# A change to a kernel

A Trainium2 kernel in raw Bass. Each change is traced through the code before it is run; then its result is given, and at the end why.

## The inputs

From the reference program:

~~~python
D_MODEL = 1024
BATCH = 1
SEQ = 256
DEPTH = 2
CHUNK = 64
N_A_LAYERS = max(1, DEPTH // 2)
N_B_LAYERS = DEPTH - N_A_LAYERS
N_HEADS = 16
HEAD_DIM = D_MODEL // N_HEADS
Q_BLOCK = 128
CONV_K = 31
N_EXPERTS = 16
N_GROUPS = 4
EXPERTS_PER_GROUP = N_EXPERTS // N_GROUPS
TOP_K = 2
D_EXPERT = D_MODEL
MOE_BLOCK = 256
ALPHA = (2.0 * DEPTH) ** 0.25
BETA = (8.0 * DEPTH) ** -0.25
LN_EPS = 1e-5
kernel_name = "yoco_conformer_fox_grouped_moe_deepnorm"
_drawn_inputs = setup_inputs
def setup_inputs(seed: int = 0) -> dict:
    key = jax.random.key(seed)
    ks = jax.random.split(key, 32)
    D, H, F, E = D_MODEL, N_HEADS, D_EXPERT, N_EXPERTS
    f32 = jnp.float32
    def nrm(i, shape, scale):
        return jax.random.normal(ks[i], shape, f32) * scale
    w_kvf = jnp.concatenate([
        nrm(20, (D, D), D ** -0.5),
        nrm(21, (D, D), BETA * D ** -0.5),
        nrm(22, (D, H), 0.1 * D ** -0.5)], axis=1)
    return {
        "x": nrm(0, (BATCH, SEQ, D), 1.0),
        "c": nrm(1, (BATCH, D), 1.0),
        "w_ada": nrm(2, (DEPTH, D, 6 * D), 0.1 * D ** -0.5),
        "b_ada": nrm(3, (DEPTH, 6 * D), 0.01),
        "ln_mix_g": 1.0 + nrm(4, (DEPTH, D), 0.02),
        "ln_mix_b": nrm(5, (DEPTH, D), 0.02),
        "ln_ffn_g": 1.0 + nrm(6, (DEPTH, D), 0.02),
        "ln_ffn_b": nrm(7, (DEPTH, D), 0.02),
        "w_pw1": nrm(8, (N_A_LAYERS, D, 2 * D), D ** -0.5),
        "b_pw1": nrm(9, (N_A_LAYERS, 2 * D), 0.01),
        "w_dw": nrm(10, (N_A_LAYERS, CONV_K, 1, D), CONV_K ** -0.5),
        "b_dw": nrm(11, (N_A_LAYERS, D), 0.01),
        "conv_ln_g": 1.0 + nrm(12, (N_A_LAYERS, D), 0.02),
        "conv_ln_b": nrm(13, (N_A_LAYERS, D), 0.02),
        "w_pw2": nrm(14, (N_A_LAYERS, D, D), BETA * D ** -0.5),
        "b_pw2": nrm(15, (N_A_LAYERS, D), 0.01),
        "w_ada_kv": nrm(16, (D, 2 * D), 0.1 * D ** -0.5),
        "b_ada_kv": nrm(17, (2 * D,), 0.01),
        "w_kvf": w_kvf,
        "b_f": 1.0 + 4.0 * jax.random.uniform(ks[23], (H,), f32),
        "w_q": nrm(24, (N_B_LAYERS, D, D), D ** -0.5),
        "w_o": nrm(25, (N_B_LAYERS, D, D), BETA * D ** -0.5),
        "router_w": nrm(26, (D, E), D ** -0.5),
        "router_b": nrm(27, (E,), 0.01),
        "w_gate": nrm(28, (DEPTH, E, D, F), D ** -0.5),
        "w_up": nrm(29, (DEPTH, E, D, F), D ** -0.5),
        "w_down": nrm(30, (DEPTH, E, F, D), BETA * F ** -0.5),
    }
def setup_inputs(seed=0):
    import zlib
    import numpy as np
    out = dict(_drawn_inputs(seed))
    spreads = {}
    factors = {'b_pw1': 3.617, 'conv_ln_g': 3.615, 'b_ada_kv': 4.046}
    for name, (base, spread) in spreads.items():
        noise = np.random.default_rng([zlib.crc32(name.encode()), seed]).standard_normal(out[name].shape)
        drawn = base * np.exp(spread * noise) if base else spread * noise
        out[name] = __import__('jax').numpy.asarray(drawn.astype(out[name].dtype))
    for name, factor in factors.items():
        out[name] = (out[name] * factor).astype(out[name].dtype)
    return out
~~~

## The kernel

This version passes the check below. Parts that the changes do not touch are left out, as marked.

~~~python
import collections
import math
from contextlib import ExitStack
import concourse.bass as bass
from concourse import mybir
F32 = mybir.dt.float32
I32 = mybir.dt.int32
ALU = mybir.AluOpType
ACT = mybir.ActivationFunctionType
AX = mybir.AxisListType
P = 128
# ... lines 12 to 17 stand in the diff
def trunk_kernel(nc, x, c, w_ada, b_ada, ln_mix_g, ln_mix_b, ln_ffn_g, ln_ffn_b,
                 w_pw1, b_pw1, w_dw, b_dw, conv_ln_g, conv_ln_b, w_pw2, b_pw2,
                 w_ada_kv, b_ada_kv, w_kvf, b_f, w_q, w_o,
                 router_w, router_b, w_gate, w_up, w_down, out):
    DEPTH, E, D, F = w_gate.shape
    SEQ = x.shape[1]
# ... lines 24 to 27 left out
    TT = SEQ // P
    KD = D // P
    KH = KD // 2
    HALF = D // 2
    PAD = TAPS - 1
# ... lines 33 to 38 stand in the diff
    FOURS = (TAPS + 3) // 4
    SHIFTED = SEQ + 4 * (FOURS - 1)
    ADA_G = 4
# ... lines 42 to 48 left out
    L_MOE0 = L_ADA1_G0 + ADA_G
# ... lines 50 to 54 left out
    L_WO = L_ADA1_G2 + ADA_G
    L_MOE1 = L_WO + 2
    LOADS = L_MOE1 + 6 * E
    EXTRA = 1
    home, earlier, visit, opens = [], [], [], {}
    waiting, last_in, visits = collections.deque(range(RING)), {}, collections.Counter()
    for i in range(LOADS):
# ... lines 62 to 66 left out
        if l is None:
            waiting = collections.deque(s for s in waiting if s < RING)
        s = waiting.popleft()
        waiting.append(s)
        home.append(s)
        earlier.append(None if i in opens else last_in.get(s))
        last_in[s] = i
        visits[s] += 1
        visit.append(visits[s])
    def halves(w):
        return w.rearrange("(h k p) f -> h p k f", h=2, p=P)
    def long_halves(w):
        return w.rearrange("(h p k) f -> h p k f", h=2, p=P)
    wide_ada = [[w_ada[l, :, g * 2048:(g + 1) * 2048].rearrange("(p j k) f -> j p k f", j=ADA_G, k=2)
                 for g in range(3)] for l in range(DEPTH)]
# ... lines 82 to 86 left out
    wv_h = long_halves(w_kvf[:, D:2 * D])
    wq_h = long_halves(w_q[0])
# ... lines 89 to 95 stand in the diff
            return ctx.enter_context(nc.sbuf_tensor(name, shape, dt))
        def sem(name):
            return ctx.enter_context(nc.semaphore(name))
        def slot(index):
            return ring[:, home[index], :] if home[index] < RING else spare
        ring = sb("ring", [P, RING, KH * D])
        xs = sb("xs", [P, TT, D])
        hs = sb("hs", [P, TT, D])
        work = sb("work", [P, 7168 + KD * SEQ])
# ... lines 105 to 115 left out
        ident = sb("ident", [P, P])
        before = sb("before", [P, P])
        upto = sb("upto", [P, P])
# ... lines 119 to 125 stand in the diff
        eps = sb("eps", [P, 1])
# ... lines 127 to 133 left out
        r_sel = sb("r_sel", [P, TT, E])
        r_gs = sb("r_gs", [P, TT, GROUPS])
# ... lines 136 to 160 stand in the diff
        U = part(KD * (SEQ + PAD + 1), to="p (k t) -> p k t", k=KD)
        CV = part(KD * SEQ, to="p (k t) -> p k t", k=KD)
        colrows = part(D)
        brow = part(D)
        SG = part(2 * SEQ, to="p (b t) -> p b t", b=2)
        crstd = part(SEQ)
        taps4 = CV[:, KD - 1, :].rearrange("p (g k m) -> p g k m", g=4, k=KD)
        at[0] = 0
# ... lines 169 to 174 left out
        nfc = part(SEQ)
        hflat = hs[:, :, :].rearrange("p t d -> p (t d)")
        PR = hflat[:, 0:1152].rearrange("p (b n) -> p b n", b=3)
        PRT = hflat[:, 1152:1920].rearrange("p (b n) -> p b n", b=2)
        at[0] = 3 * KD * SEQ
# ... lines 180 to 194 stand in the diff
        colrows_in = sem("colrows_in")
        c_in = sem("c_in")
        mods_zeroed = sem("mods_zeroed")
# ... lines 198 to 201 left out
        rows_in = [sem(f"rows_in{l}") for l in range(DEPTH)]
        x_done = sem("x_done")
        out_done = sem("out_done")
        dchain = sem("dchain")
# ... lines 206 to 241 left out
        pos_done = sem("pos_done")
        routed = sem("routed")
        G_built = sem("G_built")
        GW_built = sem("GW_built")
        X_summed = sem("X_summed")
# ... lines 247 to 253 stand in the diff
        hh_turned = sem("hh_turned")
# ... lines 255 to 261 stand in the diff
        k_copied = sem("k_copied")
# ... lines 263 to 293 left out
            return tile[:, (n % SHIFTS) * SHIFTED:(n % SHIFTS + 1) * SHIFTED]
# ... lines 295 to 306 stand in the diff
            def load(index, source):
                if index in opens:
                    sp.wait_ge(logits_done, opens[index] + 1)
                elif earlier[index] is not None:
                    sp.wait_ge(half_free, earlier[index] + 1)
                where = slot(index)
# ... lines 313 to 319 stand in the diff
                    load(index + j, w[j])
            def load_pair(index, w):
                for h in range(2):
                    load(index + h, w[h])
            def load_experts(index, l):
# ... lines 325 to 328 left out
            sp.dma_start(cact[:, :], c.rearrange("o (p k) -> (o p) k", p=P)).then_inc(c_in, 16)
# ... lines 330 to 345 left out
        def _(pool):
# ... lines 347 to 349 left out
            pool.memset(ident[:, :], 0.0).then_inc(consts, 1)
            pool.memset(before[:, :], 1.0).then_inc(consts, 1)
            pool.memset(upto[:, :], 1.0).then_inc(consts, 1)
            pool.memset(cmask[:, :], 0.0).then_inc(consts, 1)
            pool.memset(ones[:, :], 1.0).then_inc(consts, 1)
# ... lines 355 to 366 stand in the diff
                               pattern=[[1, P]], channel_multiplier=-1).then_inc(consts, 1)
            pool.affine_select(out=upto[:, :], in_=upto[:, :], compare_op=ALU.is_ge, fill=0.0, base=0,
# ... lines 369 to 375 stand in the diff
            pool.memset(plus1[64:P, 1:2], 0.0).then_inc(consts, 1)
            pool.wait_ge(consts, CONSTS - 4)
            for s in range(4):
                pool.tensor_copy(lane[32 * s:32 * s + 32, :], ident[32 * s:32 * s + 32, 32 * s:32 * s + 32]).then_inc(consts, 1)
            pool.wait_ge(consts, CONSTS)
# ... lines 381 to 383 left out
            pool.dma_start(rbias[:, :], router_b.rearrange("(o e) -> o e", o=1).to_broadcast([P, E])).then_inc(router_in, 16)
# ... lines 385 to 390 left out
            for i, f in enumerate(CONV_PE):
                if i >= 2:
                    pool.wait_ge(shift_used, 4 * (i - 1))
                for q in range(4):
                    last = pool.tensor_tensor(stacks(i)[:, q], lane[:, :].unsqueeze(1).to_broadcast([P, FOURS, 32]),
                                              taps4[:, q, f, :].unsqueeze(2).to_broadcast([P, FOURS, 32]), ALU.mult)
                last.then_inc(stack_ready, 1)
# ... lines 398 to 403 stand in the diff
                for q in range(4):
                    src = w.rearrange("(g q n) -> q g n", g=n, q=4)[q:q + 1]
                    act.dma_start(tile[32 * q:32 * q + 1, :, :], src).then_inc(signal, 16)
# ... lines 407 to 410 left out
            for r, w in ((0, w_dw[0, :, 0, :]), (ROW_BA, b_pw1.rearrange("o (r d) -> (o r) d", r=2)), (ROW_BDW, b_dw),
                         (ROW_LNG, conv_ln_g), (ROW_LNB, conv_ln_b)):
                act.dma_start(colrows[r:r + w.shape[0], :], w).then_inc(colrows_in, 16)
            act.wait_ge(c_in, 16)
            act.activation(cact[:, :], cact[:, :], ACT.Silu).then_inc(c_acted, 1)
# ... lines 416 to 421 left out
            def copy_hT():
                for b in (0, 2):
                    act.wait_ge(h_turned, 4 * turned[0] + b + 1)
                    act.activation(hT[:, 2 * b:2 * b + 2, :], PS[:, b, :].rearrange("p (k t) -> p k t", k=2),
                                   ACT.Copy).then_inc(hT_copied, 1)
                turned[0] += 1
            norms = [0]
            def layer_norm_root():
                l, of_moe = divmod(norms[0] // TT, 2)
                if of_moe:
                    act.wait_ge(sums_done, STRIPS * (l + 1))
                else:
# ... lines 434 to 440 stand in the diff
                for t in range(TT):
# ... lines 442 to 444 left out
            def moe(l):
# ... lines 446 to 491 stand in the diff
            for f in range(KD):
# ... lines 493 to 497 left out
            def take_shifted(n):
# ... lines 499 to 501 left out
                act.activation(shifted(n), PS[:, 1 + n % 3, 0:SHIFTED], ACT.Copy).then_inc(shift_copied, 1)
# ... lines 503 to 513 left out
            for k in range(KD):
                act.wait_ge(cen_ready, k + 1)
                act.activation(hflat[:, k * SEQ:(k + 1) * SEQ], CV[:, k, :], ACT.Square).then_inc(sq_ready, 1)
# ... lines 517 to 564 left out
        def _(pe):
# ... lines 566 to 666 left out
            def moe(index, l):
# ... lines 668 to 681 left out
                pe.wait_ge(sel_ready, l + 1)
# ... lines 683 to 832 stand in the diff
            pe.wait_ge(c_spread, 1)
# ... lines 834 to 1013 left out
        def _(dve):
            chain = [0]
            def link(ins):
                chain[0] += 1
                ins.then_inc(dchain, 1)
                dve.wait_ge(dchain, chain[0])
# ... lines 1020 to 1098 left out
            def moe(l):
# ... lines 1100 to 1103 left out
                dve.tensor_tensor(r_ex[:, :, :], r_p[:, :, :], r_s[:, :].unsqueeze(2).to_broadcast([P, TT, E]),
                                  ALU.subtract).then_inc(lmax_ready, 1)
# ... lines 1106 to 1119 left out
                link(dve.tensor_scalar(r_gs[:, :, :], r_gr[:, :, :], 1.0, None, ALU.is_lt))
                gb = r_gs[:, :, :].rearrange("p t g -> p (t g)").unsqueeze(2).to_broadcast([P, 2 * GROUPS, PER])
                dve.tensor_tensor(selg, selg, gb, ALU.mult).then_inc(sel_ready, 1)
                link(dve.tensor_tensor(wg, wg, gb, ALU.mult))
# ... lines 1124 to 1203 stand in the diff
            link(dve.memset(U[:, :, PAD + SEQ:PAD + SEQ + 1], 0.0))
            dve.wait_ge(consts, CONSTS)
            dve.wait_ge(c_acted, 1)
            dve.tensor_copy(crep[:, :, :], cact[:, :].unsqueeze(2).to_broadcast([P, KD, 32])).then_inc(c_spread, 1)
# ... lines 1208 to 1221 left out
            for step, f, *taps in DVE_STEPS:
                if step == "u":
                    dve.wait_ge(sig_ready, f + 1)
                    dve.scalar_tensor_tensor(out=U[:, f, PAD:PAD + SEQ], in0=PS[:, f, 0:SEQ],
                                             scalar=colv[:, f, ROW_BA:ROW_BA + 1], in1=SG[:, f % 2, :],
                                             op0=ALU.add, op1=ALU.mult).then_inc(u_ready, 1)
                    continue
                first, count = taps
                first = (first,) if isinstance(first, int) else first
                for i in range(count):
                    for fc, j0 in zip(f, first):
                        j = j0 + i
                        if j == 0:
                            dve.wait_ge(u_ready, fc + 1)
                            ins = dve.tensor_scalar(CV[:, fc, :], U[:, fc, 0:SEQ], colv[:, fc, 0:1],
                                                    colv[:, fc, ROW_BDW:ROW_BDW + 1], ALU.mult, ALU.add)
                        else:
                            dve.wait_ge(dchain, tap_done[fc])
                            ins = dve.scalar_tensor_tensor(out=CV[:, fc, :], in0=U[:, fc, j:j + SEQ],
# ... lines 1241 to 1320 left out
def kernel(**inputs):
# ... lines 1322 to 1331 left out
    shape = arrays["in_x_dram"].shape
# ... lines 1333 to 1336 left out
~~~

## The check

Each version is built for the chip and then run in the instruction-level simulator with its race detector on. The run must end, and the outputs must be finite and agree with the reference within bounds. A version can fail by a data race, a semaphore race, a deadlock, NaN or inf, wrong values, a read of memory that it has not written, or a refusal by the build. The simulator fills memory that was never written with NaN and refuses most reads of bytes that still belong to an earlier tile.

## Change 1, to the kernel above

~~~diff
--- before.py
+++ after.py
@@ -12,6 +12,7 @@
 BANK = 512
 SLOTS = 32
 STRIPS = 4
+MOST_BLOCKS = 32
 RING = 8
 MASKED = -1e30
 LN_EPS = 1e-5
@@ -33,6 +34,7 @@
     ALPHA = (2.0 * DEPTH) ** 0.25
     assert (D, F, TT, HD, E, DEPTH) == (1024, 1024, 2, 64, GROUPS * PER, 2)
     QUART = D // STRIPS
+    NC = QUART // P
     assert HALF == BANK and SLOTS * STRIPS == P
     ROW_BA, ROW_BB, ROW_BDW, ROW_LNG, ROW_LNB = range(TAPS, TAPS + 5)
     NROWS = TAPS + 5
@@ -89,7 +91,7 @@
     wo_h = halves(w_o[0])
     gate_h = w_gate.rearrange("l e (h p k) f -> (l e) h p k f", h=2, p=P)
     up_h = w_up.rearrange("l e (h p k) f -> (l e) h p k f", h=2, p=P)
-    down_h = w_down.rearrange("l e (h q p c) f -> (l e) h p q c f", h=2, q=2, c=2)
+    down_h = w_down.rearrange("l e (h q p c) f -> (l e) h p q c f", h=2, p=P, c=NC)
     ctx = ExitStack()
     with ctx:
         def sb(name, shape, dt=F32):
@@ -119,7 +121,9 @@
         ones = sb("ones", [P, P])
         ones_d = sb("ones_d", [P, P])
         lane = sb("lane", [P, 32])
-        slot1 = sb("slot1", [P, SEQ + SLOTS])
+        slots = sb("slots", [P, SLOTS])
+        limits = sb("limits", [P, SEQ // SLOTS])
+        ahead = sb("ahead", [P, E, E])
         cmask = sb("cmask", [P, P])
         plus1 = sb("plus1", [P, 3])
         later = sb("later", [P, 2 * GROUPS, PER])
@@ -136,25 +140,31 @@
         r_gc = sb("r_gc", [P, TT, GROUPS])
         r_gr = sb("r_gr", [P, TT, GROUPS])
         r_w = sb("r_w", [P, TT, E])
-        r_pos = sb("r_pos", [P, TT, E + 1])
-        r_wn = sb("r_wn", [P, TT, E + 1])
+        r_pos = sb("r_pos", [P, TT, E])
+        r_wn = sb("r_wn", [P, TT, E])
         r_s = sb("r_s", [P, TT])
-        r_over = sb("r_over", [1, E, SEQ // SLOTS])
-        r_n = sb("r_n", [1, E])
-        blocks_i = sb("blocks_i", [1, E], I32)
+        r_n = sb("r_n", [P, E])
+        r_start = sb("r_start", [P, E])
+        r_all = sb("r_all", [P, 1])
+        place = [sb(f"place{i}", [P, TT]) for i in range(2)]
+        share = [sb(f"share{i}", [P, TT]) for i in range(2)]
+        blocks_i = sb("blocks_i", [1, E + 1], I32)
         at = [0]
         def part(n, **kw):
             a = work[:, at[0]:at[0] + n]
             at[0] += n
             return a.rearrange(kw["to"], **{k: v for k, v in kw.items() if k != "to"}) if kw else a
         Xg = part(QUART)
-        XT = [part(QUART, to="p (c s) -> p c s", c=2) for _ in range(2)]
-        hh = [part(QUART) for _ in range(2)]
-        hhT = [part(QUART, to="p (c s) -> p c s", c=2) for _ in range(2)]
-        yb = [part(QUART) for _ in range(2)]
+        XT = part(QUART, to="p (c s) -> p c s", c=NC)
+        hh = part(QUART)
+        hhT = part(QUART, to="p (c s) -> p c s", c=NC)
+        yb = part(QUART)
         G = part(TT * SLOTS, to="p (t s) -> p t s", t=TT)
-        GW = part(TT * P, to="p (t r s) -> p t r s", t=TT, r=STRIPS)
-        GWT = [part(SEQ) for _ in range(2)]
+        GW = [part(TT * P, to="p (t r s) -> p t r s", t=TT, r=STRIPS) for _ in range(2)]
+        GWT = part(SEQ)
+        r_over = part(E * SEQ // SLOTS, to="p (e m) -> p e m", e=E)
+        r_before = part(E * E, to="p (e f) -> p e f", e=E)
+        r_hit = part(TT * E, to="p (t e) -> p t e", t=TT)
         assert at[0] <= 7168 + KD * SEQ - EXTRA * KH * D
         spare = work[:, 7168 + KD * SEQ - KH * D:7168 + KD * SEQ]
         at[0] = 0
@@ -180,15 +190,11 @@
         ltok, fq, rmax, nmax, rsum, rinv = (part(TT * HEADS, to="p (t h) -> p t h", t=TT) for _ in range(6))
         PS = ctx.enter_context(nc.psum_tensor("PS", [P, 8, BANK], F32))
         B_GATE, B_UP, B_Y, B_M = 4, 5, 6, 7
-        X_BANK = 6
-        Kind = collections.namedtuple("Kind", "tile gate up hh gw down")
-        def left(bank):
-            return PS[:, bank, 0:QUART]
-        def right(bank):
-            return PS[:, bank, QUART:2 * QUART]
-        ALONE = Kind(1, left(4), left(5), left(7), left(7), left(5))
-        FIRST = Kind(0, left(4), right(4), left(7), left(5), left(7))
-        SECOND = Kind(1, left(5), right(5), left(4), left(7), left(5))
+        gate_ps, up_ps, X_ps, XT_ps = (PS[:, b, 0:QUART] for b in (4, 5, 6, 7))
+        hhT_ps, y_ps, GWT_ps = gate_ps, up_ps, PS[:, 6, 0:SEQ]
+        def sums(t, s):
+            at = QUART * (STRIPS * t + s) if STRIPS == 2 else BANK * s + QUART * t
+            return PS[:, at // BANK, at % BANK:at % BANK + QUART]
         landed = [sem(f"landed{i}") for i in range(RING + EXTRA)]
         half_free = sem("half_free")
         consts = sem("consts")
@@ -247,7 +253,9 @@
         X_copied = sem("X_copied")
         X_turned = sem("X_turned")
         XT_copied = sem("XT_copied")
+        gate_half = sem("gate_half")
         gate_done = sem("gate_done")
+        up_half = sem("up_half")
         up_done = sem("up_done")
         sil_ready = sem("sil_ready")
         hh_ready = sem("hh_ready")
@@ -255,7 +263,11 @@
         hhT_copied = sem("hhT_copied")
         GW_turned = sem("GW_turned")
         GWT_copied = sem("GWT_copied")
+        down_half = sem("down_half")
         down_done = sem("down_done")
+        none_pending = sem("none_pending")
+        counted = sem("counted")
+        weighed = sem("weighed")
         sums_done = sem("sums_done")
         yb_copied = sem("yb_copied")
         k_done = sem("k_done")
@@ -295,12 +307,13 @@
         def stacks(i):
             tile = hs[:, :, :].rearrange("p t d -> p (t d)")
             return tile[:, (i % 2) * D:(i % 2 + 1) * D].rearrange("p (g m c) -> p g m c", g=4, c=32)
-        CONSTS = 21
+        CONSTS = 26
         COLROWS = 16 * 5
         LATER = 16 * 9
         ROUTER = 16 * 6
         ROWS = 16 * 4
         SPREADS0 = 10
+        COUNTED, WEIGHED = 6, 5
         block = ctx.enter_context(nc.Block())
         @block.sync
         def _(sp):
@@ -313,7 +326,7 @@
                 if len(source.shape) == 3:
                     where = where.rearrange("p (k f) -> p k f", k=source.shape[1])
                 else:
-                    where = where.rearrange("p (q c f) -> p q c f", q=2, c=2)
+                    where = where.rearrange("p (q c f) -> p q c f", q=source.shape[1], c=NC)
                 sp.dma_start(where, source).then_inc(landed[home[index]], 16)
             def load_wide(index, w):
                 for j in range(ADA_G):
@@ -355,12 +368,15 @@
             pool.memset(ones_d[:, :], 1.0 / D).then_inc(consts, 1)
             pool.memset(plus1[:, :], 1.0).then_inc(consts, 1)
             pool.memset(eps[:, :], LN_EPS).then_inc(consts, 1)
-            slot1i = hflat[:, 0:SEQ + SLOTS].bitcast(I32)
-            pool.iota(slot1i, [[1, SEQ + SLOTS]], base=1 - SLOTS, channel_multiplier=0).then_inc(consts, 1)
+            slots_i = hflat[:, 0:SLOTS].bitcast(I32)
+            pool.iota(slots_i, [[1, SLOTS]], base=1, channel_multiplier=0).then_inc(consts, 1)
+            limits_i = hflat[:, SLOTS:SLOTS + SEQ // SLOTS].bitcast(I32)
+            pool.iota(limits_i, [[SLOTS, SEQ // SLOTS]], base=0, channel_multiplier=0).then_inc(consts, 1)
+            pool.memset(ahead[:, :, :], float(SLOTS)).then_inc(consts, 1)
             for v in range(PER):
                 last = pool.memset(later[:, :, v:v + 1], float(PER - 1 - v))
             last.then_inc(consts, 1)
-            pool.wait_ge(consts, 10)
+            pool.wait_ge(consts, 12)
             pool.affine_select(out=ident[:, :], in_=ident[:, :], compare_op=ALU.not_equal, fill=1.0, base=0,
                                pattern=[[1, P]], channel_multiplier=-1).then_inc(consts, 1)
             pool.affine_select(out=before[:, :], in_=before[:, :], compare_op=ALU.is_gt, fill=0.0, base=0,
@@ -369,7 +385,12 @@
                                pattern=[[1, P]], channel_multiplier=-1).then_inc(consts, 1)
             pool.affine_select(out=cmask[:, :], in_=cmask[:, :], compare_op=ALU.is_ge, fill=MASKED, base=0,
                                pattern=[[-1, P]], channel_multiplier=1).then_inc(consts, 1)
-            pool.tensor_copy(slot1[:, :], slot1i).then_inc(consts, 1)
+            pool.tensor_copy(slots[:, :], slots_i).then_inc(consts, 1)
+            pool.tensor_copy(limits[:, :], limits_i).then_inc(consts, 1)
+            pool.affine_select(out=ahead[:, :, :], in_=ahead[:, :, :], compare_op=ALU.is_gt, fill=0.0, base=0,
+                               pattern=[[1, E], [-1, E]], channel_multiplier=0).then_inc(consts, 1)
+            pool.wait_ge(consts, CONSTS - 7)
+            pool.memset(limits[:, 0:1], -1.0).then_inc(consts, 1)
             pool.wait_ge(consts, CONSTS - 6)
             pool.memset(plus1[0:64, 0:1], 0.0).then_inc(consts, 1)
             pool.wait_ge(consts, CONSTS - 5)
@@ -398,6 +419,19 @@
             pool.wait_ge(spread_used, SPREADS0)
             for r, w in enumerate((ln_mix_g, ln_mix_b, ln_ffn_g, ln_ffn_b)):
                 pool.dma_start(lnrows[32 * r:32 * r + 1, :], w[1:2, :]).then_inc(rows_in[1], 16)
+            def pass_tiles_on(l):
+                pool.wait_ge(routed, l + 1)
+                for e in range(E):
+                    blocks = pool.value_load(blocks_i[0:1, e:e + 1], min_val=1, max_val=SEQ // SLOTS)
+                    pool.reg_add(n_pool, n_pool, blocks)
+                    n = pool.snap(n_pool)
+                    for used in (gate_half, gate_done, up_half, up_done, down_half, down_done):
+                        pool.wait_ge(used, n)
+                        pool.sem_inc(half_free, 1)
+            n_pool = ctx.enter_context(pool.register("blocks_pool"))
+            pool.reg_mov(n_pool, 0)
+            for l in range(DEPTH):
+                pass_tiles_on(l)
         @block.scalar
         def _(act):
             def load_bias(tile, w, n, signal):
@@ -434,7 +468,10 @@
                     act.wait_ge(y_ready, l + 1)
                 for t in range(TT):
                     if of_moe:
-                        y, dst = PS[:, 0:STRIPS, QUART * t:QUART * (t + 1)], hs[:, t, :].rearrange("p (b n) -> p b n", b=STRIPS)
+                        if STRIPS == 4:
+                            y, dst = PS[:, 0:STRIPS, QUART * t:QUART * (t + 1)], hs[:, t, :].rearrange("p (b n) -> p b n", b=STRIPS)
+                        else:
+                            y, dst = PS[:, 2 * t:2 * t + 2, :].rearrange("p b n -> p (b n)"), hs[:, t, :]
                     else:
                         y, dst = PS[:, 2 * t:2 * t + 2, :].rearrange("p b n -> p (b n)"), hs[:, t, :]
                     act.activation(dst, y, ACT.Copy).then_inc(y_read, 1)
@@ -446,46 +483,22 @@
                 act.wait_ge(lmax_ready, l + 1)
                 act.activation(r_ex[:, :, :], r_ex[:, :, :], ACT.Exp).then_inc(lexp_ready, 1)
                 def take_x(n):
-                    act.wait_ge(X_summed, n)
-                    act.activation(Xg, PS[:, X_BANK, 0:QUART], ACT.Copy).then_inc(X_copied, 1)
-                def silu(n, kind):
+                    act.wait_ge(X_summed, n + l)
+                    act.activation(Xg, X_ps, ACT.Copy).then_inc(X_copied, 1)
+                def block_of(n):
                     act.wait_ge(gate_done, n)
-                    act.activation(hh[kind.tile], kind.gate, ACT.Silu).then_inc(sil_ready, 1)
-                def take_hhT(n, kind):
+                    act.activation(hh, gate_ps, ACT.Silu).then_inc(sil_ready, 1)
+                    take_x(n + 1)
                     act.wait_ge(hh_turned, n)
-                    act.activation(hhT[kind.tile].rearrange("p c s -> p (c s)"), kind.hh, ACT.Copy).then_inc(hhT_copied, 1)
-                def take_y(n, kind):
+                    act.activation(hhT.rearrange("p c s -> p (c s)"), hhT_ps, ACT.Copy).then_inc(hhT_copied, 1)
                     act.wait_ge(down_done, n)
-                    act.activation(yb[kind.tile], kind.down, ACT.Copy).then_inc(yb_copied, 1)
-                def alone(n, more):
-                    silu(n, ALONE)
-                    if more:
-                        take_x(n + 1)
-                    take_hhT(n, ALONE)
-                    take_y(n, ALONE)
-                    act.reg_add(n_act, n_act, 1)
-                def pair(n, more):
-                    take_x(n + 1)
-                    silu(n, FIRST)
-                    silu(n + 1, SECOND)
-                    if more:
-                        take_x(n + 2)
-                    take_hhT(n, FIRST)
-                    take_hhT(n + 1, SECOND)
-                    take_y(n, FIRST)
-                    take_y(n + 1, SECOND)
-                    act.reg_add(n_act, n_act, 2)
+                    act.activation(yb, y_ps, ACT.Copy).then_inc(yb_copied, 1)
                 act.wait_ge(routed, l + 1)
                 take_x(act.snap(n_act) + 1)
-                for e in range(E):
-                    blocks = act.value_load(blocks_i[0:1, e:e + 1], min_val=1, max_val=SEQ // SLOTS)
-                    with act.If(blocks < 2):
-                        alone(act.snap(n_act) + 1, e < E - 1)
-                    with act.If(blocks > 1):
-                        with act.If(blocks > 2):
-                            with act.Fori(0, blocks - 2):
-                                alone(act.snap(n_act) + 1, True)
-                        pair(act.snap(n_act) + 1, e < E - 1)
+                blocks = act.value_load(blocks_i[0:1, E:E + 1], min_val=E, max_val=MOST_BLOCKS)
+                with act.Fori(0, blocks):
+                    block_of(act.snap(n_act) + 1)
+                    act.reg_add(n_act, n_act, 1)
             n_act = ctx.enter_context(act.register("blocks_act"))
             act.reg_mov(n_act, 0)
             copy_hT()
@@ -683,150 +696,85 @@
                 pe.matmul(PS[:, B_UP, 0:E], before[:, :], r_sel[:, 0, :], start=True, stop=True)
                 pe.matmul(PS[:, B_UP, E:2 * E], ones[:, :], r_sel[:, 0, :], start=True, stop=False)
                 pe.matmul(PS[:, B_UP, E:2 * E], before[:, :], r_sel[:, 1, :], start=False, stop=True)
-                pe.matmul(PS[0:1, B_M, 0:E], ones[:, 0:1], r_sel[:, 0, :], start=True, stop=False)
-                pe.matmul(PS[0:1, B_M, 0:E], ones[:, 0:1], r_sel[:, 1, :], start=False,
-                          stop=True).then_inc(pos_done, 1)
+                pe.matmul(PS[:, B_M, 0:E], ones[:, :], r_sel[:, 0, :], start=True, stop=False)
+                pe.matmul(PS[:, B_M, 0:E], ones[:, :], r_sel[:, 1, :], start=False, stop=True).then_inc(pos_done, 1)
                 if l == 0:
                     for j in range(ADA_G // 2, ADA_G):
                         ada_load(L_ADA1_G0, j, B_Y)
                 if l == 0:
                     zero_sums()
                     pe.wait_ge(ada_added, 5)
-                def leave(ins, gone):
-                    if gone:
-                        ins.then_inc(half_free, gone)
-                def sum_x(n, gone=0):
-                    pe.wait_ge(G_built, n)
+                def sum_x(n):
+                    pe.wait_ge(G_built, n + l)
                     for t in range(TT):
                         for q in range(STRIPS):
-                            last = pe.matmul(PS[SLOTS * q:SLOTS * (q + 1), X_BANK, 0:QUART], G[:, t, :],
+                            last = pe.matmul(X_ps[SLOTS * q:SLOTS * (q + 1), :], G[:, t, :],
                                              hs[:, t, q * QUART:(q + 1) * QUART], start=(t == 0),
                                              stop=(t == TT - 1), tile_position=(0, SLOTS * q),
                                              skip_group_check=True)
-                            if t == q == 0:
-                                leave(last, gone)
                     last.then_inc(X_summed, 1)
                 def turn_x(n):
-                    pe.wait_ge(X_copied, n)
-                    for cc in range(2):
-                        last = pe.transpose(PS[:, X_BANK, QUART + cc * P:QUART + (cc + 1) * P],
-                                            Xg[:, cc * P:(cc + 1) * P], ident[:, :])
+                    pe.wait_ge(X_copied, n + l)
+                    for cc in range(NC):
+                        last = pe.transpose(XT_ps[:, cc * P:(cc + 1) * P], Xg[:, cc * P:(cc + 1) * P], ident[:, :])
                     last.then_inc(X_turned, 1)
-                def strips(load, h, rows, dst, gone=0, signal=None):
+                def strips(load, h, rows, dst, signal):
                     arrived(load + h)
                     for kk in range(KH):
-                        q, cc = 2 * h + kk // 2, kk % 2
+                        q, cc = divmod(KH * h + kk, NC)
                         for s in range(STRIPS):
                             last = pe.matmul(dst[SLOTS * s:SLOTS * (s + 1), :], rows[:, cc, SLOTS * q:SLOTS * (q + 1)],
                                              quarter(load + h, kk, KH)[:, QUART * s:QUART * (s + 1)],
                                              start=(h == 0 and kk == 0), stop=(h == 1 and kk == KH - 1),
                                              tile_position=(0, SLOTS * s), skip_group_check=True)
-                            if kk == s == 0:
-                                leave(last, gone)
-                    if signal is not None:
-                        last.then_inc(signal, 1)
-                def turn_hh(n, kind, gone=0):
+                    last.then_inc(signal, 1)
+                def turn_hh(n):
                     pe.wait_ge(hh_ready, n)
-                    columns = hh[kind.tile].rearrange("s (p c) -> s c p", c=2)
-                    for cc in range(2):
-                        last = pe.transpose(kind.hh[:, cc * P:(cc + 1) * P], columns[:, cc, :], ident[:, :])
-                        if cc == 0:
-                            leave(last, gone)
+                    columns = hh.rearrange("s (p c) -> s c p", c=NC)
+                    for cc in range(NC):
+                        last = pe.transpose(hhT_ps[:, cc * P:(cc + 1) * P], columns[:, cc, :], ident[:, :])
                     last.then_inc(hh_turned, 1)
-                def turn_gw(n, kind, gone=0):
+                def turn_gw(n):
                     pe.wait_ge(GW_built, n)
                     for t in range(TT):
-                        last = pe.transpose(kind.gw[:, t * P:(t + 1) * P],
-                                            GW[:, t, :, :].rearrange("p r s -> p (r s)"), ident[:, :])
-                        if t == 0:
-                            leave(last, gone)
+                        last = pe.transpose(GWT_ps[:, t * P:(t + 1) * P],
+                                            GW[0][:, t, :, :].rearrange("p r s -> p (r s)"), ident[:, :])
                     last.then_inc(GW_turned, 1)
-                def combine(n, kind, closes=False):
+                def combine(n, closes=False):
                     pe.wait_ge(yb_copied, n)
                     pe.wait_ge(GWT_copied, n)
                     for t in range(TT):
                         for s in range(STRIPS):
-                            last = pe.matmul(PS[:, s, QUART * t:QUART * (t + 1)],
-                                      GWT[kind.tile][SLOTS * s:SLOTS * (s + 1), t * P:(t + 1) * P],
-                                      yb[kind.tile][SLOTS * s:SLOTS * (s + 1), :], start=False,
+                            last = pe.matmul(sums(t, s),
+                                      GWT[SLOTS * s:SLOTS * (s + 1), t * P:(t + 1) * P],
+                                      yb[SLOTS * s:SLOTS * (s + 1), :], start=False,
                                       stop=(closes and t == TT - 1), tile_position=(SLOTS * s, 0),
                                       skip_group_check=True)
                             if closes and t == TT - 1:
                                 last.then_inc(sums_done, 1)
-                def open_gate(n, load):
-                    pe.wait_ge(XT_copied, n)
-                    strips(load, 0, XT[0], ALONE.gate)
-                def alone(n, load, frees, more, pending):
-                    if pending:
-                        combine(n - 1, ALONE)
-                    strips(load, 1, XT[0], ALONE.gate, signal=gate_done)
-                    strips(load + 2, 0, XT[0], ALONE.up, gone=2 * frees)
-                    strips(load + 2, 1, XT[0], ALONE.up, gone=frees, signal=up_done)
-                    if more:
-                        sum_x(n + 1, gone=frees)
-                        turn_hh(n, ALONE)
-                        turn_x(n + 1)
-                    else:
-                        turn_hh(n, ALONE, gone=frees)
+                def block_of(n, load):
+                    pe.wait_ge(XT_copied, n + l)
+                    strips(load, 0, XT, gate_ps, gate_half)
+                    combine(n)
+                    strips(load, 1, XT, gate_ps, gate_done)
+                    strips(load + 2, 0, XT, up_ps, up_half)
+                    strips(load + 2, 1, XT, up_ps, up_done)
+                    sum_x(n + 1)
+                    turn_hh(n)
+                    turn_x(n + 1)
+                    turn_gw(n)
                     pe.wait_ge(hhT_copied, n)
-                    strips(load + 4, 0, hhT[1], ALONE.down)
-                    strips(load + 4, 1, hhT[1], ALONE.down, gone=frees, signal=down_done)
-                    turn_gw(n, ALONE, gone=frees)
-                    pe.reg_add(n_pe, n_pe, 1)
-                def pair(n, load, more, pending):
-                    sum_x(n + 1)
-                    if pending:
-                        combine(n - 1, ALONE)
-                    turn_x(n + 1)
-                    strips(load, 1, XT[0], FIRST.gate, signal=gate_done)
-                    pe.wait_ge(XT_copied, n + 1)
-                    strips(load, 0, XT[1], SECOND.gate)
-                    strips(load, 1, XT[1], SECOND.gate, signal=gate_done)
-                    pe.wait_ge(sil_ready, n)
-                    strips(load + 2, 0, XT[0], FIRST.up, gone=2)
-                    pe.wait_ge(sil_ready, n + 1)
-                    strips(load + 2, 0, XT[1], SECOND.up)
-                    strips(load + 2, 1, XT[0], FIRST.up, gone=1, signal=up_done)
-                    strips(load + 2, 1, XT[1], SECOND.up, signal=up_done)
-                    if more:
-                        sum_x(n + 2, gone=1)
-                        turn_hh(n, FIRST)
-                    else:
-                        turn_hh(n, FIRST, gone=1)
-                    turn_hh(n + 1, SECOND)
-                    if more:
-                        turn_x(n + 2)
-                    turn_gw(n, FIRST)
-                    pe.wait_ge(hhT_copied, n)
-                    strips(load + 4, 0, hhT[0], FIRST.down)
-                    pe.wait_ge(hhT_copied, n + 1)
-                    pe.wait_ge(GWT_copied, n)
-                    strips(load + 4, 0, hhT[1], SECOND.down)
-                    strips(load + 4, 1, hhT[0], FIRST.down, gone=1, signal=down_done)
-                    strips(load + 4, 1, hhT[1], SECOND.down, signal=down_done)
-                    pe.wait_ge(yb_copied, n)
-                    turn_gw(n + 1, SECOND, gone=1)
-                    combine(n, FIRST)
-                    pe.reg_add(n_pe, n_pe, 2)
+                    strips(load + 4, 0, hhT, y_ps, down_half)
+                    strips(load + 4, 1, hhT, y_ps, down_done)
                 pe.wait_ge(routed, l + 1)
-                first = pe.snap(n_pe) + 1
-                sum_x(first)
-                turn_x(first)
+                sum_x(pe.snap(n_pe) + 1)
+                turn_x(pe.snap(n_pe) + 1)
                 for e in range(E):
-                    load, more, pending = index + 6 * e, e < E - 1, e > 0
                     blocks = pe.value_load(blocks_i[0:1, e:e + 1], min_val=1, max_val=SEQ // SLOTS)
-                    open_gate(pe.snap(n_pe) + 1, load)
-                    with pe.If(blocks < 2):
-                        alone(pe.snap(n_pe) + 1, load, 1, more, pending)
-                    with pe.If(blocks > 1):
-                        with pe.If(blocks > 2):
-                            with pe.Fori(0, blocks - 2):
-                                alone(pe.snap(n_pe) + 1, load, 0, True, pending)
-                                if not pending:
-                                    combine(pe.snap(n_pe), ALONE)
-                                open_gate(pe.snap(n_pe) + 1, load)
-                        pair(pe.snap(n_pe) + 1, load, more, pending)
-                combine(pe.snap(n_pe), ALONE, closes=True)
+                    with pe.Fori(0, blocks):
+                        block_of(pe.snap(n_pe) + 1, index + 6 * e)
+                        pe.reg_add(n_pe, n_pe, 1)
+                combine(pe.snap(n_pe) + 1, closes=True)
             n_pe = ctx.enter_context(pe.register("blocks_pe"))
             pe.reg_mov(n_pe, 0)
             pe.wait_ge(consts, CONSTS)
@@ -1124,80 +1072,84 @@
                 link(dve.tensor_reduce(r_s[:, :], r_w[:, :, :], AX.X, ALU.add))
                 link(dve.reciprocal(r_s[:, :], r_s[:, :]))
                 link(dve.tensor_tensor(r_wn[:, :, 0:E], r_w[:, :, :], r_s[:, :].unsqueeze(2).to_broadcast([P, TT, E]), ALU.mult))
+                dve.memset(GWT, 0.0).then_inc(none_pending, 1)
+                if l == 0:
+                    dve.memset(yb, 0.0).then_inc(none_pending, 1)
+                dve.wait_ge(none_pending, 2 + l)
+                if l == 0:
+                    dve.sem_inc(yb_copied, 1)
+                    dve.sem_inc(GWT_copied, 1)
                 dve.wait_ge(pos_done, l + 1)
                 dve.wait_ge(sel_ready, l + 1)
-                link(dve.scalar_tensor_tensor(out=r_pos[:, :, 0:E],
-                                              in0=PS[:, B_UP, 0:TT * E].rearrange("p (t e) -> p t e", t=TT),
-                                              scalar=1.0, in1=r_sel[:, :, :], op0=ALU.add, op1=ALU.mult))
-                cnt = PS[0:1, B_M, 0:E]
-                NB = SEQ // SLOTS
-                limits = slot1[0:1, SLOTS - 1:SLOTS - 1 + SEQ].rearrange("o (m s) -> o m s", s=SLOTS)[:, :, 0]
-                link(dve.tensor_tensor(r_over[:, :, :], cnt.unsqueeze(2).to_broadcast([1, E, NB]),
-                                       limits.unsqueeze(1).to_broadcast([1, E, NB]), ALU.is_gt))
+                link(dve.tensor_tensor(r_over[:, :, :], PS[:, B_M, 0:E].unsqueeze(2).to_broadcast([P, E, SEQ // SLOTS]),
+                                       limits[:, :].unsqueeze(1).to_broadcast([P, E, SEQ // SLOTS]), ALU.is_gt))
                 link(dve.tensor_reduce(r_n[:, :], r_over[:, :, :], AX.X, ALU.add))
-                link(dve.tensor_scalar(blocks_i[:, :], r_n[:, :], 1.0, None, ALU.max))
+                dve.tensor_copy(blocks_i[:, 0:E], r_n[0:1, :]).then_inc(counted, 1)
+                dve.tensor_reduce(r_all[:, :], r_n[:, :], AX.X, ALU.add).then_inc(counted, 1)
+                link(dve.tensor_tensor(r_before[:, :, :], ahead[:, :, :],
+                                       r_n[:, :].unsqueeze(1).to_broadcast([P, E, E]), ALU.mult))
+                link(dve.tensor_reduce(r_start[:, :], r_before[:, :, :], AX.X, ALU.add))
+                link(dve.scalar_tensor_tensor(out=r_pos[:, :, :],
+                                              in0=PS[:, B_UP, 0:TT * E].rearrange("p (t e) -> p t e", t=TT), scalar=1.0,
+                                              in1=r_start[:, :].unsqueeze(1).to_broadcast([P, TT, E]),
+                                              op0=ALU.add, op1=ALU.add))
+                link(dve.tensor_tensor(r_pos[:, :, :], r_pos[:, :, :], r_sel[:, :, :], ALU.mult))
+                dve.tensor_reduce(place[0][:, :], r_pos[:, :, :], AX.X, ALU.max).then_inc(counted, 1)
+                dve.tensor_reduce(place[1][:, :], r_pos[:, :, :], AX.X, ALU.add).then_inc(counted, 1)
+                dve.wait_ge(counted, COUNTED * l + 4)
+                dve.tensor_copy(blocks_i[:, E:E + 1], r_all[0:1, :]).then_inc(counted, 1)
+                dve.tensor_tensor(place[1][:, :], place[1][:, :], place[0][:, :], ALU.subtract).then_inc(counted, 1)
+                dve.wait_ge(counted, COUNTED * (l + 1))
                 dve.sem_inc(routed, 1)
+                def build_G():
+                    for t in range(TT):
+                        last = dve.tensor_scalar(G[:, t, :], slots[:, :], place[0][:, t:t + 1], None, ALU.is_equal)
+                    link(last)
+                    for t in range(TT):
+                        last = dve.scalar_tensor_tensor(out=G[:, t, :], in0=slots[:, :], scalar=place[1][:, t:t + 1],
+                                                        in1=G[:, t, :], op0=ALU.is_equal, op1=ALU.add)
+                    last.then_inc(G_built, 1)
+                def build_GW():
+                    every = slots[:, :].unsqueeze(1).to_broadcast([P, STRIPS, SLOTS])
+                    for i in range(2):
+                        for t in range(TT):
+                            last = dve.tensor_scalar(GW[i][:, t, :, :], every, place[i][:, t:t + 1], share[i][:, t:t + 1],
+                                                     ALU.is_equal, ALU.mult)
+                    link(last)
+                    dve.tensor_tensor(GW[0], GW[0], GW[1], ALU.add).then_inc(GW_built, 1)
+                def take_xT(n):
+                    dve.wait_ge(X_turned, n + l)
+                    dve.tensor_copy(XT.rearrange("p c s -> p (c s)"), XT_ps).then_inc(XT_copied, 1)
+                def block_of(n):
+                    build_GW()
+                    for i in range(2):
+                        last = dve.tensor_scalar(place[i][:, :], place[i][:, :], float(SLOTS), None, ALU.subtract)
+                    link(last)
+                    build_G()
+                    dve.wait_ge(up_done, n)
+                    dve.wait_ge(sil_ready, n)
+                    dve.tensor_tensor(hh, hh, up_ps, ALU.mult).then_inc(hh_ready, 1)
+                    take_xT(n + 1)
+                    dve.wait_ge(GW_turned, n)
+                    dve.tensor_copy(GWT, GWT_ps).then_inc(GWT_copied, 1)
+                build_G()
                 if l == 0:
                     add_ada(modv[1], 0, B_Y)
-                def slots_of(end_slot):
-                    return slot1[:, bass.ds(end_slot, SLOTS)]
-                def build_G(e, end_slot):
-                    for t in range(TT):
-                        last = dve.tensor_scalar(G[:, t, :], slots_of(end_slot), r_pos[:, t, e:e + 1], None,
-                                                 ALU.is_equal)
-                    last.then_inc(G_built, 1)
-                def build_GW(e, end_slot):
-                    slots = slots_of(end_slot).unsqueeze(1).to_broadcast([P, STRIPS, SLOTS])
-                    for t in range(TT):
-                        last = dve.tensor_scalar(GW[:, t, :, :], slots, r_pos[:, t, e:e + 1],
-                                                 r_wn[:, t, e:e + 1], ALU.is_equal, ALU.mult)
-                    last.then_inc(GW_built, 1)
-                def take_xT(n, second):
-                    dve.wait_ge(X_turned, n)
-                    dve.tensor_copy(XT[second].rearrange("p c s -> p (c s)"), PS[:, X_BANK, QUART:2 * QUART]).then_inc(XT_copied, 1)
-                def times_up(n, kind):
-                    dve.wait_ge(up_done, n)
-                    dve.wait_ge(sil_ready, n)
-                    dve.tensor_tensor(hh[kind.tile], hh[kind.tile], kind.up, ALU.mult).then_inc(hh_ready, 1)
-                def take_weights(n, kind):
-                    dve.wait_ge(GW_turned, n)
-                    dve.tensor_copy(GWT[kind.tile], kind.gw).then_inc(GWT_copied, 1)
-                def alone(n, e, slot_end, next_e, next_end):
-                    build_GW(e, slot_end)
-                    if next_e is not None:
-                        build_G(next_e, next_end)
-                    times_up(n, ALONE)
-                    if next_e is not None:
-                        take_xT(n + 1, 0)
-                    take_weights(n, ALONE)
+                dve.tensor_tensor(r_hit[:, :, :], r_pos[:, :, :],
+                                  place[0][:, :].unsqueeze(2).to_broadcast([P, TT, E]), ALU.is_equal).then_inc(weighed, 1)
+                dve.wait_ge(weighed, WEIGHED * l + 1)
+                dve.tensor_tensor(r_hit[:, :, :], r_hit[:, :, :], r_wn[:, :, :], ALU.mult).then_inc(weighed, 1)
+                dve.wait_ge(weighed, WEIGHED * l + 2)
+                dve.tensor_reduce(share[0][:, :], r_hit[:, :, :], AX.X, ALU.add).then_inc(weighed, 1)
+                dve.tensor_tensor(r_wn[:, :, :], r_wn[:, :, :], r_hit[:, :, :], ALU.subtract).then_inc(weighed, 1)
+                dve.wait_ge(weighed, WEIGHED * l + 4)
+                dve.tensor_reduce(share[1][:, :], r_wn[:, :, :], AX.X, ALU.add).then_inc(weighed, 1)
+                dve.wait_ge(weighed, WEIGHED * (l + 1))
+                take_xT(dve.snap(n_dve) + 1)
+                blocks = dve.value_load(blocks_i[0:1, E:E + 1], min_val=E, max_val=MOST_BLOCKS)
+                with dve.Fori(0, blocks):
+                    block_of(dve.snap(n_dve) + 1)
                     dve.reg_add(n_dve, n_dve, 1)
-                def pair(n, e, slot_end, next_e):
-                    build_G(e, slot_end)
-                    build_GW(e, slot_end - SLOTS)
-                    take_xT(n + 1, 1)
-                    if next_e is not None:
-                        build_G(next_e, SLOTS)
-                    times_up(n, FIRST)
-                    times_up(n + 1, SECOND)
-                    if next_e is not None:
-                        take_xT(n + 2, 0)
-                    take_weights(n, FIRST)
-                    build_GW(e, slot_end)
-                    take_weights(n + 1, SECOND)
-                    dve.reg_add(n_dve, n_dve, 2)
-                dve.wait_ge(routed, l + 1)
-                build_G(0, SLOTS)
-                take_xT(dve.snap(n_dve) + 1, 0)
-                for e in range(E):
-                    next_e = e + 1 if e < E - 1 else None
-                    blocks = dve.value_load(blocks_i[0:1, e:e + 1], min_val=1, max_val=SEQ // SLOTS)
-                    with dve.If(blocks < 2):
-                        alone(dve.snap(n_dve) + 1, e, SLOTS, next_e, SLOTS)
-                    with dve.If(blocks > 1):
-                        with dve.If(blocks > 2):
-                            with dve.Fori(0, blocks - 2) as j:
-                                alone(dve.snap(n_dve) + 1, e, (j + 1) * SLOTS, e, (j + 2) * SLOTS)
-                        pair(dve.snap(n_dve) + 1, e, blocks * SLOTS, next_e)
             n_dve = ctx.enter_context(dve.register("blocks_dve"))
             dve.reg_mov(n_dve, 0)
             dve.memset(U[:, :, 0:PAD], 0.0)
~~~

### Trace

1. Hunks in order.
- Constants: `MOST_BLOCKS = 32`, and `NC = QUART // P` = 2. The `down_h` pattern is restated with `p=P, c=NC`.
- SBUF: `slot1` gives way to `slots`, `limits`, `ahead`. `r_n` and `r_start` span 128 partitions, `place` and `share` are new, and `blocks_i` gains a total at column E. `r_over` moves into `work`, beside the new `r_before` and `r_hit`. `XT`, `hh`, `hhT`, `yb`, `GWT` become single; `GW` becomes double.
- PSUM: gate/hhT in bank 4, up/y in 5, X/GWT in 6, XT in 7, sums in 0-3.
- Semaphores: `gate_half`, `up_half`, `down_half`, `none_pending`, `counted`, `weighed`; `CONSTS` becomes 26.
- Sync: the down tile view takes q from the source.
- Pool: new constants, then `pass_tiles_on`, which increments `half_free`.
- Scalar, PE, DVE: pairs and branches give way to one `block_of` loop over all blocks.

2. Constants. Five memsets, `ones_d`, `plus1`, `eps` make 8; two iotas 10; `ahead` 11; `later` 12, matching `wait_ge(consts, 12)`. Four selects, two copies and the `ahead` select bring 19 = `CONSTS - 7`. The `limits[:, 0:1]` memset gives 20, the `plus1` memsets 21 and 22 = `CONSTS - 4`, and four `lane` copies 26. Every threshold agrees.

3. Layouts. `down_h` has q = 1024/(2·128·2) = 2, as before. In `strips`, `divmod(KH * h + kk, NC)` gives (0,0), (0,1), (1,0), (1,1) for h=0 and (2,0)..(3,1) for h=1: the old pairs. `sums(t, s)` starts at 512s + 256t, so row tile s has bank s to itself.

4. Block numbering. `limits` is -1, 32, 64, .. 224, so a count of 0 gives one block, 32 gives one, 33 two. `ahead[e,f]` keeps 32 where e - f > 0, hence `r_start[e]` is 32 times the earlier blocks. Can the total exceed 32? With 512 assignments and z empty experts it is at most z + (512 + 31(16-z))/32, below 32 for z ≤ 14. `MOST_BLOCKS` holds.

5. Placement. A token's two selected `r_pos` values are distinct and at least 1, and the others are 0. Max goes to `place[0]`, sum minus max to `place[1]`. `r_hit` compares with the unsubtracted `place[0]`, since it precedes the loop; `share[0]` and `share[1]` therefore get the matching weights. Each block subtracts 32 after `build_GW` and before the next `build_G`, with a `link` on either side.

6. DVE counts. `counted` has two increments after `r_n`, two for `place`, wait at 4, then two more: 6. `weighed` waits at 1, 2, 4, 5 with increments to match. `none_pending` receives two in layer 0 and one in layer 1, agreeing with `2 + l`.

7. First and later blocks. DVE's `sem_inc` puts `yb_copied` and `GWT_copied` at 1, so `combine(1)` adds zeros times zeros. After block n both reach n+1, which `combine(n+1)` awaits. Can the ACT increment race with the DVE seed on `yb_copied`? ACT waits for `down_done` n=1, and PE issues that only after `combine(1)` saw the seed: ordered.

8. Layer 1. With n0 blocks in layer 0, `G_built`, `X_summed`, `X_copied`, `X_turned`, `XT_copied` each reach n0+1. Their layer 1 waits use n + l = n0+2. The first `combine(n0+1)` meets an already satisfied count; is `GWT` zero by then? The memset is awaited through `none_pending` before `sem_inc(routed, 1)`, and PE waits on `routed`. `yb` is not cleared again, but its bytes were written in earlier phases, and zero times finite values adds nothing. The attention lines that reuse `work` are mostly left out.

9. PSUM reuse. Bank 4: `turn_hh` waits for `hh_ready`, after DVE waited `sil_ready`; the next gate follows `hhT_copied`. Bank 5: down follows `hh_ready`, and the next up follows `combine`, which waits for `yb_copied`. Bank 6: `turn_gw` follows `turn_x`'s wait on `X_copied`; the next `sum_x` follows `GWT_copied`. Bank 7: XT is rewritten only after `XT_copied`. The Trainium skill's PSUM page makes collisions a matter of bank and quadrant; no two engines meet in one here. Router reads of banks 5 and 7 precede `routed`, and bank 6's `add_ada` is fenced by `ada_added`.

10. SBUF reuse. `XT` is rewritten after `X_turned`, which follows the up strips on PE. `GWT` is rewritten after `GW_turned`, behind `combine`; `yb` after `down_done`; `G` after the previous `take_xT`; `GW` after `GW_turned`. The single buffers are covered.

11. A cycle? PE at `sum_x(n+1)` needs `G_built`, which DVE issues before waiting `up_done`. PE at `turn_x` needs ACT's `take_x`, placed before `hh_turned`. DVE's `take_xT(n+1)` needs only that. Nothing closes a loop. The final extra `sum_x` selects nothing and writes zeros.

12. Pool relay. For an expert ending at cumulative block n, Pool waits on six PE counters in PE order and adds six to `half_free`, in tile order. Six live tiles fit a ring of eight, so a repeated block keeps its weights. Earlier PE increments are ordered before Pool's first through `gate_half`. Pool first waits `spread_used` at `SPREADS0`; its producer is left out, so whether that comes before layer 0's experts cannot be confirmed.

13. Who increments `half_free` after layer 0? PE's later tiles presumably do, in left-out lines. With eight slots, the two tiles behind expert 15 depend only on expert 14's releases, so PE could use one and increment without having waited for Pool's last increments. A wait such as expert 15's last tile could then be met by a PE increment. The tile itself would already be consumed, since PE finished expert 15 first, so values are safe; a strict semaphore check could object. PE must first finish `combine` and whatever follows, while Pool needs only a few sequencer operations. Left open: the deciding PE lines are not printed.

14. `blocks_i` in layer 1. Pool's last layer 0 read precedes its increments for expert 15, which SP needs for later loads, and layer 1 routing needs those loads. That orders the overwrite.

15. Operands. Pool touches no PSUM. `r_over` and `r_pos` each take one PSUM input, and `GW` uses two fp32 pointer scalars, which the vector engine page allows. `work` use ends at 2528 elements, less than before.

16. Weighing. Counts, banks and buffers close in both layers. The riskiest new access is the zeroed `GWT` read by `combine`, closed by `dve.wait_ge(none_pending, 2 + l)` ahead of `routed`. The remaining doubt is the shared `half_free` at the end of layer 0, a possible semaphore race. The forecast is a pass, with that reservation.

Verdict before the run: it passes the check (chance of passing: 62 in 100).

### Result

The version failed with a data race.

~~~text
RaceCondition: Single-core race (core 0)
READ(work) without proper synchronization with prior op WRITE(work) which is DVE instruction #295, but this READ is only synchronized with DVE instructions through #292.
Prior Instruction I-8686 : DVE TensorScalarPtr out=[dt.float32@work_set+1344:[[9216, 128], [1, 128]]] in=[dt.float32@slots_set:[[32, 128], [0, 4], [1, 32]], dt.float32@place0_set:[[2, 128], [1, 1]], dt.float32@share0_set:[[2, 128], [1, 1]]] op0=AluOpType.is_equal reverse0=False op1=AluOpType.mult reverse1=False apply_transpose=False is_tensor_scalar_addr=False is_scalar_tensor_tensor=False is_tensor_tensor_scan=False negate_second_output=False 
Current Instruction I-8691 : DVE TensorTensor wait:S[dchain]>=197 out=[dt.float32@work_set+1344:[[9216, 128], [1, 256]]] in=[dt.float32@work_set+1344:[[9216, 128], [1, 256]], dt.float32@work_set+1600:[[9216, 128], [1, 256]]] op=AluOpType.add  update:S[GW_built]++1
~~~

## Trying a fix

The READ, I-8691 in `build_GW`, adds `GW[0]` and `GW[1]`. The prior WRITE, I-8686 (DVE #295), fills `GW[0]` at t = 0. `link` fixes its wait while the program is built, here `dchain` >= 197, but the change puts three links inside `Fori`. The first pass raises `dchain` to 199, so the next pass waits for nothing. Counting 14 DVE instructions per block, #292 is the previous block's `hh` product, reached through `hh_ready` and `GW_turned`. Later links weaken too. The three repeated fences need counts that follow `n`; a semaphore each supplies them and keeps `dchain` static. The place subtraction and `build_G` carry the same slip. A PE wait also closes step 13's doubt: later PE releases likely overtake Pool's last `half_free` increments.

~~~diff
--- before.py
+++ after.py
@@ -269,4 +269,7 @@
         counted = sem("counted")
         weighed = sem("weighed")
+        GW_laid = sem("GW_laid")
+        place_moved = sem("place_moved")
+        G_laid = sem("G_laid")
         sums_done = sem("sums_done")
         yb_copied = sem("yb_copied")
@@ -776,4 +779,5 @@
                         pe.reg_add(n_pe, n_pe, 1)
                 combine(pe.snap(n_pe) + 1, closes=True)
+                pe.wait_ge(half_free, index + 6 * E)
             n_pe = ctx.enter_context(pe.register("blocks_pe"))
             pe.reg_mov(n_pe, 0)
@@ -1102,13 +1106,16 @@
                 dve.wait_ge(counted, COUNTED * (l + 1))
                 dve.sem_inc(routed, 1)
-                def build_G():
+                def settle(ins, signal, n):
+                    ins.then_inc(signal, 1)
+                    dve.wait_ge(signal, n)
+                def build_G(fence):
                     for t in range(TT):
                         last = dve.tensor_scalar(G[:, t, :], slots[:, :], place[0][:, t:t + 1], None, ALU.is_equal)
-                    link(last)
+                    fence(last)
                     for t in range(TT):
                         last = dve.scalar_tensor_tensor(out=G[:, t, :], in0=slots[:, :], scalar=place[1][:, t:t + 1],
                                                         in1=G[:, t, :], op0=ALU.is_equal, op1=ALU.add)
                     last.then_inc(G_built, 1)
-                def build_GW():
+                def build_GW(n):
                     every = slots[:, :].unsqueeze(1).to_broadcast([P, STRIPS, SLOTS])
                     for i in range(2):
@@ -1116,5 +1123,5 @@
                             last = dve.tensor_scalar(GW[i][:, t, :, :], every, place[i][:, t:t + 1], share[i][:, t:t + 1],
                                                      ALU.is_equal, ALU.mult)
-                    link(last)
+                    settle(last, GW_laid, n)
                     dve.tensor_tensor(GW[0], GW[0], GW[1], ALU.add).then_inc(GW_built, 1)
                 def take_xT(n):
@@ -1122,9 +1129,9 @@
                     dve.tensor_copy(XT.rearrange("p c s -> p (c s)"), XT_ps).then_inc(XT_copied, 1)
                 def block_of(n):
-                    build_GW()
+                    build_GW(n)
                     for i in range(2):
                         last = dve.tensor_scalar(place[i][:, :], place[i][:, :], float(SLOTS), None, ALU.subtract)
-                    link(last)
-                    build_G()
+                    settle(last, place_moved, n)
+                    build_G(lambda ins: settle(ins, G_laid, n))
                     dve.wait_ge(up_done, n)
                     dve.wait_ge(sil_ready, n)
@@ -1133,5 +1140,5 @@
                     dve.wait_ge(GW_turned, n)
                     dve.tensor_copy(GWT, GWT_ps).then_inc(GWT_copied, 1)
-                build_G()
+                build_G(link)
                 if l == 0:
                     add_ada(modv[1], 0, B_Y)
~~~

Each of the three semaphores rises once per block and is awaited at `n`, which runs on across both layers, so every pass waits for its own writes and `dchain` again matches its static counts. The `half_free` wait orders Pool's releases before PE's later ones; a release total below `index + 6 * E` would hang there. Step 12's unprinted producer of `spread_used` could still stall the Pool relay. A pass is somewhat more likely than not. Chance of passing: 62 in 100.

The patched version deadlocked.

~~~text
DeadlockException: Deadlock detected!
simulate(): machine quiescent with 43 timeline(s) still parked — deadlock:
  core 0 I-116: parked on SemWait { wait: SyncWait { sync_type: semaphore, id: 109, ant_name: Some("half_free"), wait_mode: sem_ge_imm, wait_value: Some(27), wait_reg: None }, receive_overhead_ns: 0 }
  core 0 I-1522: parked on SemWait { wait: SyncWait { sync_type: semaphore, id: 163, ant_name: Some("X_summed"), wait_mode: sem_ge_reg, wait_value: None, wait_reg: Some("Activation_tmp_1519") }, receive_overhead_ns: 8 }
  core 0 I-1524: parked on DeviceAcquire { device: Engine { engine: Activation, component: WAIT_STAGE }, role: OTHER, parts: DeviceParts { mask: 65535, mode: 0 } }
  core 0 I-1526: parked on DeviceAcquire { device: Engine { engine: Activation, component: WAIT_STAGE }, role: OTHER, parts: DeviceParts { mask: 65535, mode: 0 } }
[cut]
~~~

### A second try, on top of the first

The race message is gone and a stall appears that it hid; the run stops too early to test the new PE wait. SP is parked on `half_free` >= 27 and Activation on an `X_summed` wait; the rest is cut. `load` waits for `earlier + 1`, so tile 26 is unreleased. That is likely `L_MOE0`: nine slots hold tiles 26 to 34, leaving the second expert without its second up half. PE then cannot reach `sum_x(n + 1)`. Only Pool releases expert tiles, and the change put `pass_tiles_on` behind `pool.wait_ge(spread_used, SPREADS0)`. Step 12 left that producer open; its last spread likely follows layer 0's experts, closing a cycle. The relay of layer 0 must precede that wait; the layer 1 rows and relay follow.

~~~diff
--- before.py
+++ after.py
@@ -420,7 +420,4 @@
                                               taps4[:, q, f, :].unsqueeze(2).to_broadcast([P, FOURS, 32]), ALU.mult)
                 last.then_inc(stack_ready, 1)
-            pool.wait_ge(spread_used, SPREADS0)
-            for r, w in enumerate((ln_mix_g, ln_mix_b, ln_ffn_g, ln_ffn_b)):
-                pool.dma_start(lnrows[32 * r:32 * r + 1, :], w[1:2, :]).then_inc(rows_in[1], 16)
             def pass_tiles_on(l):
                 pool.wait_ge(routed, l + 1)
@@ -434,6 +431,9 @@
             n_pool = ctx.enter_context(pool.register("blocks_pool"))
             pool.reg_mov(n_pool, 0)
-            for l in range(DEPTH):
-                pass_tiles_on(l)
+            pass_tiles_on(0)
+            pool.wait_ge(spread_used, SPREADS0)
+            for r, w in enumerate((ln_mix_g, ln_mix_b, ln_ffn_g, ln_ffn_b)):
+                pool.dma_start(lnrows[32 * r:32 * r + 1, :], w[1:2, :]).then_inc(rows_in[1], 16)
+            pass_tiles_on(1)
         @block.scalar
         def _(act):
~~~

Layer 0's relay now needs only `routed` and PE's counters, so tile 26 is released whatever produces `spread_used`. The layer 1 rows load after the relay, and their first use likely lies beyond layer 0's experts. SP's wait for 27 implies that the earlier waits up to 26 passed, which fits PE's wait at `index + 6 * E`. Risks are unprinted users of `rows_in[1]` and reuse of `work` in layer 1. A pass is more likely than not. Chance of passing: 66 in 100.

The patched version passed the check.

The pass confirms the per-block fences and the earlier relay together: the patch cures both the race and the stall (the patched version was not run on a chip). Layer 1's rows now load after layer 0's relay. The two patched versions differ only in Pool's order, so Pool stood at the `spread_used` wait, and that count needs layer 0's releases; the lines that raise it are not printed. No run tested PE's `half_free` wait alone. `L_MOE0` = 26, the nine slots in use there and the first use of `rows_in[1]` remain guesses at left-out lines.

## Why change 1 failed

`link` counts in Python, `chain[0] += 1`, while `dve.Fori(0, blocks)` repeats one body, so a threshold that `link` sets in it orders the first trip of layer 0 alone. The removed `alone`, the body of the old DVE loop, called no `link`.

The second rule: a queue runs in order, so a wait placed ahead of work that its own producer needs never ends. Before the change `leave` put the releases on PE's own matmuls and transposes, out of reach of Pool's queue.

On a chip, the Vector engine page says DRAIN does not make same-engine read-after-write safe. For the add, an intervening op or late tail may hide it. But the surplus also voids layer 1's `link`s, such as `tensor_reduce(r_s...)` before `reciprocal`, so harm is likely; not run.

The trace in hindsight. Step 5 went wrong. It closed with "Each block subtracts 32 after `build_GW` and before the next `build_G`, with a `link` on either side", taking `link` as a wait that orders every trip, though its definition is printed.

Step 6 counted `counted`, `weighed` and `none_pending` but left out `dchain`, the one counter both incremented inside the loop and awaited by a constant. Step 10 checked buffer reuse, not DVE's own read of `GW` after writing it.

Step 11 looked for a cycle among PE, ACT and DVE and left out Pool and SP, where the stall arose, so its "Nothing closes a loop" was false. Step 12 named the right wait and left its producer open, but step 16 dropped that doubt: it kept the one about `half_free` and wrote "Counts, banks and buffers close in both layers", which was false for `dchain`.

Step 13's race is neither confirmed nor cleared: the patched version adds a wait against it, and no run reached the end of layer 0 without that wait. Step 1 also gave PE one loop over all blocks, while PE keeps a loop per expert; neither failure turned on that.

To carry over. When a change moves work into a run-time loop, check every wait in the body for a threshold counted in Python: run the second trip with real semaphore values, and the code after the loop too, since surplus increments also satisfy later waits. When it moves releases to another engine, check each wait ahead of them in that engine's queue.
